# Spreading the per-token 1/rms across partitions on the TensorEngine, the scratch layout around it, and an early Sqrt on ScalarE

A Trainium2 kernel in raw Bass, reviewed for correctness before it was run.

## The reference

~~~python
import jax, jax.numpy as jnp
from jax import lax
import numpy as np
D_MODEL = 1024
BATCH = 1
SEQ = 1024
DEPTH = 2
N_MIXERS = 3
POOL_WINDOWS = (2, 4, 8, 16)
POOL_GROUPS = len(POOL_WINDOWS)
POOL_GROUP_DIM = D_MODEL // POOL_GROUPS
SGU_CHUNK = 128
SGU_WIDTH = D_MODEL
SGU_HEAD_DIM = 128
SGU_HEADS = SGU_WIDTH // SGU_HEAD_DIM
MLA_HEADS = 16
MLA_Q_LORA = 256
MLA_KV_LORA = 128
MLA_NOPE = 128
MLA_ROPE = 64
MLA_V = 128
ROPE_THETA = 10000.0
Q_BLOCK = 128
D_FF = 4 * D_MODEL
RMS_EPS = 1e-6
LN_EPS = 1e-5
MAX_POS_OFFSET = 4096
N_POOL_LAYERS = len(range(0, DEPTH, N_MIXERS))
N_SGU_LAYERS = len(range(1, DEPTH, N_MIXERS))
N_MLA_LAYERS = len(range(2, DEPTH, N_MIXERS))
def rmsnorm(x, g):
    xf = x.astype(jnp.float32)
    y = xf * lax.rsqrt(jnp.mean(xf * xf, axis=-1, keepdims=True) + RMS_EPS)
    return (y * g.astype(jnp.float32)).astype(x.dtype)
def layernorm(x, g, b):
    xf = x.astype(jnp.float32)
    mu = jnp.mean(xf, axis=-1, keepdims=True)
    xc = xf - mu
    var = jnp.mean(xc * xc, axis=-1, keepdims=True)
    y = xc * lax.rsqrt(var + LN_EPS)
    return (y * g.astype(jnp.float32) + b.astype(jnp.float32)).astype(x.dtype)
def modulate(h, shift, scale):
    return h * (1.0 + scale[:, None, :]) + shift[:, None, :]
def pool_mixer(h, w, scale):
    B_, S_, _ = h.shape
    hf = h.astype(jnp.float32).reshape(B_, S_, POOL_GROUPS, POOL_GROUP_DIM)
    cs = jnp.cumsum(hf, axis=1)
    cs = jnp.concatenate([jnp.zeros_like(cs[:, :1]), cs], axis=1)
    t = jnp.arange(S_, dtype=jnp.float32)
    outs = []
    for gi, win in enumerate(POOL_WINDOWS):
        csg = cs[:, :, gi]
        upper = csg[:, 1:]
        lower = jnp.concatenate([jnp.zeros_like(csg[:, :win - 1]), csg[:, :S_ - win + 1]], axis=1)
        count = jnp.minimum(t + 1.0, float(win))[None, :, None]
        outs.append((upper - lower) / count - hf[:, :, gi])
    pooled = jnp.stack(outs, axis=2).astype(h.dtype)
    y = jnp.einsum('bsgc,gcd->bsgd', pooled, w).reshape(B_, S_, D_MODEL)
    return y * scale
def sgu_mixer(h, w_in, ln_g, ln_b, w_s, b_s, w_out):
    B_, S_, _ = h.shape
    z = jax.nn.gelu(h @ w_in, approximate=False)
    u, v = jnp.split(z, 2, axis=-1)
    v = layernorm(v, ln_g, ln_b)
    nc = S_ // SGU_CHUNK
    v = v.reshape(B_, nc, SGU_CHUNK, SGU_HEADS, SGU_HEAD_DIM)
    mask = jnp.tril(jnp.ones((SGU_CHUNK, SGU_CHUNK), dtype=bool))
    ws = jnp.where(mask[None], w_s, 0)
    mixed = jnp.einsum('hts,bnshc->bnthc', ws, v) + b_s.T[None, None, :, :, None]
    gated = u * mixed.reshape(B_, S_, SGU_WIDTH)
    return gated @ w_out
def apply_rope(x, cos, sin):
    x1, x2 = jnp.split(x, 2, axis=-1)
    return jnp.concatenate([x1 * cos - x2 * sin, x2 * cos + x1 * sin], axis=-1)
def mla_mixer(h, positions, w_dq_dkv, q_norm_g, kv_norm_g, w_uq, w_ukv, w_o):
    B_, S_, _ = h.shape
    lat = h @ w_dq_dkv
    c_q, c_kv, k_rope = jnp.split(lat, [MLA_Q_LORA, MLA_Q_LORA + MLA_KV_LORA], axis=-1)
    c_q = rmsnorm(c_q, q_norm_g)
    c_kv = rmsnorm(c_kv, kv_norm_g)
    q = (c_q @ w_uq).reshape(B_, S_, MLA_HEADS, MLA_NOPE + MLA_ROPE)
    q_nope, q_rope = jnp.split(q, [MLA_NOPE], axis=-1)
    kv = (c_kv @ w_ukv).reshape(B_, S_, MLA_HEADS, MLA_NOPE + MLA_V)
    k_nope, v = jnp.split(kv, [MLA_NOPE], axis=-1)
    inv_freq = ROPE_THETA ** (-jnp.arange(0, MLA_ROPE, 2, dtype=jnp.float32) / MLA_ROPE)
    ang = positions.astype(jnp.float32)[..., None] * inv_freq
    cos, sin = jnp.cos(ang), jnp.sin(ang)
    q_rope = apply_rope(q_rope.astype(jnp.float32), cos[:, :, None], sin[:, :, None]).astype(h.dtype)
    k_rope = apply_rope(k_rope.astype(jnp.float32), cos, sin).astype(h.dtype)
    sm_scale = (MLA_NOPE + MLA_ROPE) ** -0.5
    nb = S_ // Q_BLOCK
    def to_blocks(t):
        return jnp.moveaxis(t.reshape(B_, nb, Q_BLOCK, *t.shape[2:]), 1, 0)
    k_idx = jnp.arange(S_)
    def attend_block(args):
        qn, qr, blk = args
        s = jnp.einsum('bqhd,bkhd->bhqk', qn, k_nope, preferred_element_type=jnp.float32)
        s = s + jnp.einsum('bqhr,bkr->bhqk', qr, k_rope, preferred_element_type=jnp.float32)
        q_idx = blk * Q_BLOCK + jnp.arange(Q_BLOCK)
        causal = k_idx[None, :] <= q_idx[:, None]
        s = jnp.where(causal[None, None], s * sm_scale, -1e30)
        p = jax.nn.softmax(s, axis=-1).astype(v.dtype)
        return jnp.einsum('bhqk,bkhd->bqhd', p, v)
    out = lax.map(attend_block, (to_blocks(q_nope), to_blocks(q_rope), jnp.arange(nb)))
    out = jnp.moveaxis(out, 0, 1).reshape(B_, S_, MLA_HEADS * MLA_V)
    return out @ w_o
def sq_relu_mlp(h, w1, w2):
    return jnp.square(jax.nn.relu(h @ w1)) @ w2
def first_inputs(seed: int = 0) -> dict:
    key = jax.random.key(seed)
    ks = jax.random.split(key, 32)
    f32 = jnp.float32
    def nrm(k, shape, std):
        return jax.random.normal(k, shape, f32) * std
    def gain(k, shape):
        return 1.0 + 0.1 * jax.random.normal(k, shape, f32)
    x = jax.random.normal(ks[0], (BATCH, SEQ, D_MODEL), f32)
    c = jax.random.normal(ks[1], (BATCH, D_MODEL), f32)
    offset = jax.random.randint(ks[2], (BATCH, 1), 0, MAX_POS_OFFSET, dtype=jnp.int32)
    positions = (offset + jnp.arange(SEQ, dtype=jnp.int32)[None, :]).astype(jnp.int32)
    return {
        'x': x,
        'c': c,
        'positions': positions,
        'ada_w': nrm(ks[3], (DEPTH, D_MODEL, 6 * D_MODEL), 0.5 * D_MODEL ** -0.5),
        'ada_b': nrm(ks[4], (DEPTH, 6 * D_MODEL), 0.02),
        'norm_mix_g': gain(ks[5], (DEPTH, D_MODEL)),
        'norm_mlp_g': gain(ks[6], (DEPTH, D_MODEL)),
        'pool_w': nrm(ks[7], (N_POOL_LAYERS, POOL_GROUPS, POOL_GROUP_DIM, POOL_GROUP_DIM), POOL_GROUP_DIM ** -0.5),
        'pool_scale': gain(ks[8], (N_POOL_LAYERS, D_MODEL)),
        'sgu_w_in': nrm(ks[9], (N_SGU_LAYERS, D_MODEL, 2 * SGU_WIDTH), D_MODEL ** -0.5),
        'sgu_ln_g': gain(ks[10], (N_SGU_LAYERS, SGU_WIDTH)),
        'sgu_ln_b': nrm(ks[11], (N_SGU_LAYERS, SGU_WIDTH), 0.02),
        'sgu_w_s': nrm(ks[12], (N_SGU_LAYERS, SGU_HEADS, SGU_CHUNK, SGU_CHUNK), SGU_CHUNK ** -0.5),
        'sgu_b_s': gain(ks[13], (N_SGU_LAYERS, SGU_HEADS, SGU_CHUNK)),
        'sgu_w_out': nrm(ks[14], (N_SGU_LAYERS, SGU_WIDTH, D_MODEL), SGU_WIDTH ** -0.5),
        'mla_w_dq_dkv': nrm(ks[15], (N_MLA_LAYERS, D_MODEL, MLA_Q_LORA + MLA_KV_LORA + MLA_ROPE), D_MODEL ** -0.5),
        'mla_q_norm_g': gain(ks[16], (N_MLA_LAYERS, MLA_Q_LORA)),
        'mla_kv_norm_g': gain(ks[17], (N_MLA_LAYERS, MLA_KV_LORA)),
        'mla_w_uq': nrm(ks[18], (N_MLA_LAYERS, MLA_Q_LORA, MLA_HEADS * (MLA_NOPE + MLA_ROPE)), MLA_Q_LORA ** -0.5),
        'mla_w_ukv': nrm(ks[19], (N_MLA_LAYERS, MLA_KV_LORA, MLA_HEADS * (MLA_NOPE + MLA_V)), MLA_KV_LORA ** -0.5),
        'mla_w_o': nrm(ks[20], (N_MLA_LAYERS, MLA_HEADS * MLA_V, D_MODEL), (MLA_HEADS * MLA_V) ** -0.5),
        'mlp_w1': nrm(ks[21], (DEPTH, D_MODEL, D_FF), D_MODEL ** -0.5),
        'mlp_w2': nrm(ks[22], (DEPTH, D_FF, D_MODEL), D_FF ** -0.5),
        'final_g': gain(ks[23], (D_MODEL,)),
    }
def first_block(x, c, positions, ada_w, ada_b, norm_mix_g, norm_mlp_g, pool_w, pool_scale,
              sgu_w_in, sgu_ln_g, sgu_ln_b, sgu_w_s, sgu_b_s, sgu_w_out,
              mla_w_dq_dkv, mla_q_norm_g, mla_kv_norm_g, mla_w_uq, mla_w_ukv, mla_w_o,
              mlp_w1, mlp_w2, final_g):
    c_act = jax.nn.silu(c)
    for i in range(DEPTH):
        mod = c_act @ ada_w[i] + ada_b[i]
        sh1, sc1, g1, sh2, sc2, g2 = jnp.split(mod, 6, axis=-1)
        h = modulate(rmsnorm(x, norm_mix_g[i]), sh1, sc1)
        kind, j = i % N_MIXERS, i // N_MIXERS
        if kind == 0:
            y = pool_mixer(h, pool_w[j], pool_scale[j])
        elif kind == 1:
            y = sgu_mixer(h, sgu_w_in[j], sgu_ln_g[j], sgu_ln_b[j], sgu_w_s[j], sgu_b_s[j], sgu_w_out[j])
        else:
            y = mla_mixer(h, positions, mla_w_dq_dkv[j], mla_q_norm_g[j], mla_kv_norm_g[j],
                          mla_w_uq[j], mla_w_ukv[j], mla_w_o[j])
        x = x + g1[:, None, :] * y
        h = modulate(rmsnorm(x, norm_mlp_g[i]), sh2, sc2)
        x = x + g2[:, None, :] * sq_relu_mlp(h, mlp_w1[i], mlp_w2[i])
    return rmsnorm(x, final_g)
DEPTH_2 = 1
GRID_W = 64
HEAD_DIM = 64
D_MIX = D_MODEL
A_HEADS = 8
A_KV_HEADS = 2
B_HEADS = 8
A_WIDTH = A_HEADS * HEAD_DIM
A_KV_WIDTH = A_KV_HEADS * HEAD_DIM
B_WIDTH = B_HEADS * HEAD_DIM
SPLITS = (A_WIDTH, A_KV_WIDTH, A_KV_WIDTH, A_WIDTH, B_WIDTH, B_WIDTH, B_WIDTH, B_WIDTH)
D_IN = sum(SPLITS)
AXIS_DIM = HEAD_DIM // 2
ROPE_PAIRS = AXIS_DIM // 2
NA_KH = 8
NA_KW = 16
NA_COL_BLOCK = 16
NA_BAND = NA_COL_BLOCK + NA_KW
EPS = 1e-6
def _rmsnorm(x, gain):
    x32 = x.astype(jnp.float32)
    y = x32 * lax.rsqrt(jnp.mean(x32 * x32, axis=-1, keepdims=True) + EPS)
    return (y * gain.astype(jnp.float32)).astype(x.dtype)
def _axial_rope_tables(seq, dtype):
    t = jnp.arange(seq, dtype=jnp.int32)
    row = (t // GRID_W).astype(jnp.float32)
    col = (t % GRID_W).astype(jnp.float32)
    inv = ROPE_THETA ** (-jnp.arange(ROPE_PAIRS, dtype=jnp.float32) * (2.0 / AXIS_DIM))
    ang_r = row[:, None] * inv[None, :]
    ang_c = col[:, None] * inv[None, :]
    ang = jnp.concatenate([ang_r, ang_r, ang_c, ang_c], axis=-1)
    return jnp.cos(ang)[:, None, :].astype(dtype), jnp.sin(ang)[:, None, :].astype(dtype)
def _rotate_half_axial(x):
    shp = x.shape
    xr = x.reshape(shp[:-1] + (2, 2, ROPE_PAIRS))
    x1 = xr[..., 0, :]
    x2 = xr[..., 1, :]
    return jnp.stack([-x2, x1], axis=-2).reshape(shp)
def _gqa_blocked(q, k, v):
    b, s, h, d = q.shape
    hk = k.shape[2]
    g = h // hk
    nb = s // Q_BLOCK
    qb = q.reshape(b, nb, Q_BLOCK, hk, g, d).transpose(1, 0, 2, 3, 4, 5)
    scale = d ** -0.5
    def block(qi):
        sc = jnp.einsum('bqkgd,bskd->bkgqs', qi, k).astype(jnp.float32) * scale
        p = jax.nn.softmax(sc, axis=-1).astype(v.dtype)
        return jnp.einsum('bkgqs,bskd->bqkgd', p, v)
    o = lax.map(block, qb)
    return o.transpose(1, 0, 2, 3, 4, 5).reshape(b, s, h * d)
def _neighbourhood_attn(q, k, v, rpb):
    b, s, h, d = q.shape
    rows = s // GRID_W
    kh = min(NA_KH, rows)
    n_cb = GRID_W // NA_COL_BLOCK
    qg = q.reshape(b, rows, GRID_W, h, d)
    kg = k.reshape(b, rows, GRID_W, h, d)
    vg = v.reshape(b, rows, GRID_W, h, d)
    c = np.arange(GRID_W)
    col_start = np.clip(c - NA_KW // 2, 0, GRID_W - NA_KW)
    band_start = np.clip(np.arange(n_cb) * NA_COL_BLOCK - NA_KW // 2, 0, GRID_W - NA_BAND)
    band_cols = band_start[:, None] + np.arange(NA_BAND)[None, :]
    qc = c.reshape(n_cb, NA_COL_BLOCK)
    qcs = col_start.reshape(n_cb, NA_COL_BLOCK)
    kc = band_cols[:, None, :]
    col_valid = (kc >= qcs[..., None]) & (kc < qcs[..., None] + NA_KW)
    col_idx = np.clip(kc - qc[..., None] + (NA_KW - 1), 0, 2 * NA_KW - 2)
    rpb_col = rpb[:, :, col_idx]
    mask = jnp.asarray(col_valid[:, :, None, :])
    scale = d ** -0.5
    def row_block(args):
        r, q_row = args
        r0 = jnp.clip(r - kh // 2, 0, rows - kh)
        k_rows = lax.dynamic_slice_in_dim(kg, r0, kh, axis=1)
        v_rows = lax.dynamic_slice_in_dim(vg, r0, kh, axis=1)
        k_band = jnp.take(k_rows, band_cols, axis=2)
        v_band = jnp.take(v_rows, band_cols, axis=2)
        qb = q_row.reshape(b, n_cb, NA_COL_BLOCK, h, d)
        sc = jnp.einsum('bjqhd,bkjchd->bhjqkc', qb, k_band).astype(jnp.float32) * scale
        row_idx = r0 + jnp.arange(kh) - r + (NA_KH - 1)
        bias = rpb_col[:, row_idx].transpose(0, 2, 3, 1, 4)
        sc = jnp.where(mask, sc + bias.astype(jnp.float32), -jnp.inf)
        p = jax.nn.softmax(sc, axis=(-2, -1)).astype(v.dtype)
        o = jnp.einsum('bhjqkc,bkjchd->bjqhd', p, v_band)
        return o.reshape(b, GRID_W, h * d)
    o = lax.map(row_block, (jnp.arange(rows), qg.transpose(1, 0, 2, 3, 4)))
    return o.transpose(1, 0, 2, 3).reshape(b, s, h * d)
def second_inputs(seed: int = 0) -> dict:
    key = jax.random.key(seed)
    ks = jax.random.split(key, 9)
    x = jax.random.normal(ks[0], (BATCH, SEQ, D_MODEL), jnp.float32)
    norm_gain = 1.0 + 0.02 * jax.random.normal(ks[1], (DEPTH_2, D_MODEL), jnp.float32)
    w_in = jax.random.normal(ks[2], (DEPTH_2, D_MODEL, D_IN), jnp.float32) * D_MODEL ** -0.5
    q_norm_a = 1.0 + 0.02 * jax.random.normal(ks[3], (DEPTH_2, HEAD_DIM), jnp.float32)
    k_norm_a = 1.0 + 0.02 * jax.random.normal(ks[4], (DEPTH_2, HEAD_DIM), jnp.float32)
    na_rpb = 0.02 * jax.random.normal(ks[5], (DEPTH_2, B_HEADS, 2 * NA_KH - 1, 2 * NA_KW - 1), jnp.float32)
    w_out = jax.random.normal(ks[6], (DEPTH_2, D_MIX, D_MODEL), jnp.float32) * D_MIX ** -0.5
    final_norm_gain = 1.0 + 0.02 * jax.random.normal(ks[7], (D_MODEL,), jnp.float32)
    return {"x": x, "norm_gain": norm_gain, "w_in": w_in, "q_norm_a": q_norm_a,
            "k_norm_a": k_norm_a, "na_rpb": na_rpb, "w_out": w_out,
            "final_norm_gain": final_norm_gain}
def second_block(x, norm_gain, w_in, q_norm_a, k_norm_a, na_rpb, w_out, final_norm_gain):
    b, s, _ = x.shape
    cos, sin = _axial_rope_tables(s, x.dtype)
    split_at = [int(v) for v in np.cumsum(SPLITS)[:-1]]
    for l in range(DEPTH_2):
        h = _rmsnorm(x, norm_gain[l])
        proj = h @ w_in[l]
        q_a, k_a, v_a, g_a, q_b, k_b, v_b, g_b = jnp.split(proj, split_at, axis=-1)
        q_a = _rmsnorm(q_a.reshape(b, s, A_HEADS, HEAD_DIM), q_norm_a[l])
        k_a = _rmsnorm(k_a.reshape(b, s, A_KV_HEADS, HEAD_DIM), k_norm_a[l])
        q_a = q_a * cos + _rotate_half_axial(q_a) * sin
        k_a = k_a * cos + _rotate_half_axial(k_a) * sin
        v_a = v_a.reshape(b, s, A_KV_HEADS, HEAD_DIM)
        o_a = _gqa_blocked(q_a, k_a, v_a) * jax.nn.silu(g_a)
        o_b = _neighbourhood_attn(q_b.reshape(b, s, B_HEADS, HEAD_DIM),
                                  k_b.reshape(b, s, B_HEADS, HEAD_DIM),
                                  v_b.reshape(b, s, B_HEADS, HEAD_DIM), na_rpb[l])
        o_b = o_b * jax.nn.silu(g_b)
        mixed = jnp.concatenate([o_a, o_b], axis=-1)
        x = x + mixed @ w_out[l]
    return _rmsnorm(x, final_norm_gain)
def setup_inputs(seed=0):
    out = dict(first_inputs(seed))
    for name, value in second_inputs(seed + 1).items():
        if name != "x":
            out[name + "_2"] = value
    return out
def reference(
    x, c, positions, ada_w, ada_b, norm_mix_g, norm_mlp_g, pool_w, pool_scale, sgu_w_in,
    sgu_ln_g, sgu_ln_b, sgu_w_s, sgu_b_s, sgu_w_out, mla_w_dq_dkv, mla_q_norm_g, mla_kv_norm_g,
    mla_w_uq, mla_w_ukv, mla_w_o, mlp_w1, mlp_w2, final_g, norm_gain_2, w_in_2, q_norm_a_2,
    k_norm_a_2, na_rpb_2, w_out_2, final_norm_gain_2,
):
    x = first_block(
        x, c, positions, ada_w, ada_b, norm_mix_g, norm_mlp_g, pool_w, pool_scale, sgu_w_in,
        sgu_ln_g, sgu_ln_b, sgu_w_s, sgu_b_s, sgu_w_out, mla_w_dq_dkv, mla_q_norm_g,
        mla_kv_norm_g, mla_w_uq, mla_w_ukv, mla_w_o, mlp_w1, mlp_w2, final_g,
    )
    return second_block(
        x, norm_gain_2, w_in_2, q_norm_a_2, k_norm_a_2, na_rpb_2, w_out_2, final_norm_gain_2,
    )
_drawn_inputs = setup_inputs
def setup_inputs(seed=0):
    import zlib
    import numpy as np
    out = dict(_drawn_inputs(seed))
    spreads = {}
    factors = {'sgu_ln_g': 4.222,
     'sgu_ln_b': 8.0,
     'sgu_b_s': 2.808,
     'norm_gain_2': 8.0,
     'q_norm_a_2': 8.0,
     'k_norm_a_2': 8.0,
     'na_rpb_2': 35.89,
     'final_norm_gain_2': 7.776}
    for name, (base, spread) in spreads.items():
        noise = np.random.default_rng([zlib.crc32(name.encode()), seed]).standard_normal(out[name].shape)
        drawn = base * np.exp(spread * noise) if base else spread * noise
        out[name] = __import__('jax').numpy.asarray(drawn.astype(out[name].dtype))
    for name, factor in factors.items():
        out[name] = (out[name] * factor).astype(out[name].dtype)
    return out
~~~

## The kernel before

This version passed the check below.

Parts that the change does not touch are left out, as marked.

~~~python
import concourse.bass as bass
import numpy as np
from concourse import mybir
F32 = mybir.dt.float32
F32R = mybir.dt.float32r
ALU = mybir.AluOpType
ACT = mybir.ActivationFunctionType
AX_X = mybir.AxisListType.X
P = 128
S = 1024
D = 1024
KT = D // P
NH = 2
H = S // NH
F = 4 * D
UC = 256
UNIT = KT * UC
CHUNKS = F // UC
FT = UC // P
MODS = 6 * KT
STAGES = 4
A_BANKS, D_BANKS = 2, 4
WINDOWS = (2, 4, 8, 16)
HD = 64
QT = S // P
GRID = 64
ROWS = S // GRID
NKH, NKW = 8, 16
SLOTS = 8
PAIR = 2 * QT
LOADED = "a unit that SyncE has loaded already"
EPS = 1e-6
LN_EPS = 1e-5
COLS = {}
# ... lines 35 to 40 left out
NCOLS = _at
# ... lines 42 to 44 left out
CONST = {}
_at = 0
for _name, _n in (("ident", P), ("tri", P), ("pairs", P), ("rot", P), ("invc", 4 * 16)):
    CONST[_name] = (_at, _at + _n)
    _at += _n
NCONST = _at
STEPS = ("start prepare ahead split weights_lo ada mods norm_pool norm pool up down values normalise_v spatial gates mix "
         "resplit spill project scale_x rotation heads v_a silu plain vals attend_start attend attend_end "
         "finish").split()
class Tally:
# ... lines 55 to 59 left out
    def __call__(self, name, more=0):
        v = self.n[name] + more
        return self.reg * self.per[name] + v if self.reg is not None and self.per.get(name) else v
    def add(self, **more):
        for name, k in more.items():
# ... lines 65 to 67 left out
    def masked(self, e):
        v = (self.n["v"] // PAIR - 4) * 4 + 2 * e + 2
        return self.reg * 4 + v if self.reg is not None else v
    def loads(self, n, first=0, ahead=0):
        v = (self.n["v"] // PAIR + 1 + ahead - first) * n
        return self.reg * (self.per["v"] // PAIR * n) + v if self.reg is not None else v
    def fill(self):
        v = self.n["u"] // STAGES + 1
        return self.reg * (self.per["u"] // STAGES) + v if self.reg is not None else v
    def loop(self, eng, count, per, body):
        start = dict(self.n)
# ... lines 79 to 85 left out
def reach(eng, sem, count):
    if not isinstance(count, int) or count > 0:
        eng.wait_ge(sem, count)
def build(nc, x_in, cols_in, const_in, ada_w, pool_w, sgu_in, sgu_ws, sgu_bs, sgu_out, w1, w2,
          rope_in, mask_in, w_in2, rpb, w_out2, out):
    top = [(nc.sbuf_base + 31) // 32 * 32]
    def sb(name, shape, dt=F32, at=None):
        size = 4 * int(np.prod(shape[1:]))
        where = top[0] if at is None else at
        if at is None:
            top[0] += (size + 31) // 32 * 32
        assert where + size <= nc.sbuf_usable_end, name
        return nc.alloc_sbuf_tensor_at(name, shape, dt, offset=where)
    cols = sb("cols", [P, NCOLS])
    const = sb("const", [P, NCONST])
    ones = sb("ones", [P, P])
    epsc = sb("epsc", [P, 3])
    c_act = sb("c_act", [P, KT])
    mod = sb("mod", [P, 2, MODS])
    gain = sb("gain", [P, 5, KT])
    pg = sb("pg", [P, KT])
    std = sb("std", [P, 4])
    std1 = sb("std1", [P, NH, 4])
    both = sb("both", [P, 4])
    g_sq = sb("g_sq", [P, KT, 2])
    rstd = sb("rstd", [P, 4])
    x_at = top[0]
    X = sb("X", [P, KT, S])
    h_at = top[0]
    Hhi = sb("Hhi", [P, KT, S], F32R)
    Hlo = sb("Hlo", [P, KT, S], F32R)
    m_at = top[0]
    Mhi = sb("Mhi", [P, 2, FT, S], F32R)
    Mlo = sb("Mlo", [P, 2, FT, S], F32R)
    Whi = sb("Whi", [P, 2, UNIT], F32R)
    Wlo = sb("Wlo", [P, 2, UNIT], F32R)
    stage = sb("stage", [P, STAGES, UNIT])
    t_at = top[0]
    TA = sb("TA", [P, 2, H])
    TB = sb("TB", [P, 2, H])
    SQ = sb("SQ", [P, 2, H])
    NB = sb("NB", [P, 4, H], at=t_at)
    diag = sb("diag", [P, H])
    SUM = sb("SUM", [P, H])
    acc_at = top[0]
    acc = sb("acc", [P, D])
    SUM2 = sb("SUM2", [P, H], at=m_at)
    Vhi = sb("Vhi", [P, 2, KT, P], F32R, at=t_at)
    Vlo = sb("Vlo", [P, 2, KT, P], F32R, at=t_at + 4 * 2 * S)
    ws = sb("ws", [P, KT, P], at=acc_at)
    bs = sb("bs", [P, KT, P])
    WShi = sb("WShi", [P, 2, P], F32R)
    WSlo = sb("WSlo", [P, 2, P], F32R)
    V = sb("V", [P, KT, D], at=m_at)
    bstat = sb("bstat", [P, KT, 2, 6], at=t_at)
    mv = sb("mv", [P, KT, 2])
    vstd = sb("vstd", [P, KT])
    vrs = sb("vrs", [P, KT])
    w_at = m_at + 32 * S
    rows = [sb(f"rows{pair}", [1, 2, D], at=where)
            for pair, where in enumerate((w_at + 4 * UNIT, w_at + 12 * UNIT, acc_at))]
    PW = sb("PW", [P, UNIT], at=acc_at)
    XN = sb("XN", [P, KT, S], at=x_at + 8 * KT * S)
    PAD = 16
    PH = sb("PH", [P, 2, PAD + S], at=m_at)
    PS = sb("PS", [P, 2, PAD + S], at=m_at + 8 * (PAD + S))
    PO = sb("PO", [P, 2, S], at=m_at + 16 * (PAD + S))
    PF = sb("PF", [P, 16], at=m_at + 24 * (PAD + S))
    QX = nc.dram_tensor("q_heads", (2, 16, HD, S), F32).ap()
    KX = nc.dram_tensor("k_heads", (2, 12, HD, S), F32).ap()
    VX = nc.dram_tensor("v_heads", (12, S, 2, HD), F32).ap()
    NF, NI = 14 * GRID, 9 * GRID
    BX = nc.dram_tensor("position_bias", (8, P, NF + NI), F32).ap()
    OH = sb("OH", [P, SLOTS, H], F32R, at=m_at)
    OL = sb("OL", [P, SLOTS, H], F32R, at=m_at + 4 * SLOTS * H)
    TA3 = sb("TA3", [P, 3, H], at=x_at + 20 * S)
    rope = sb("rope", [P, 2, S], at=acc_at)
    QN = sb("QN", [P, 2, H], at=x_at + 8 * S)
    RT = sb("RT", [P, 2, H], at=x_at + 12 * S)
    COS = sb("COS", [P, 2, H], at=t_at)
    RF = sb("RF", [P, 2, H], at=x_at + 16 * S)
    HR = sb("HR", [P, 2, 8])
    HX = sb("HX", [P, 4, P], at=t_at + 8 * S)
    VF = sb("VF", [P, NH, H], at=x_at + 26 * S)
    qg8 = sb("qg8", [P, 2])
    QS = sb("QS", [P, 2, S], F32R, at=m_at)
    KH = sb("KH", [P, 2, S], F32R, at=m_at + 8 * S)
    KL = sb("KL", [P, 2, S], F32R, at=m_at + 16 * S)
    VT = sb("VT", [P, 2, QT, P], F32R, at=m_at + 24 * S)
    bias = sb("bias", [P, 2, NF + NI], at=m_at + 32 * S)
    mask = sb("mask", [P, NF + NI], at=m_at + 32 * S + 8 * (NF + NI))
    SC = sb("biased", [P, 2, NI], at=t_at + 10 * S)
    PE_ = sb("probs", [P, 2, S], at=t_at)
# ... lines 179 to 184 left out
    OT = sb("OT", [P, 2, H], at=acc_at)
    OS = sb("OS", [P, 2, H], at=acc_at + 8 * H)
    x_saved = nc.dram_tensor("x_saved", (D, S), F32).ap()
    PS_ALL = nc.alloc_psum_tensor("banks", [P, 8, H], F32)
    A, Dn, B6, B7 = PS_ALL[:, 0:2, :], PS_ALL[:, 2:6, :], PS_ALL[:, 6, :], PS_ALL[:, 7, :]
    SB_, TP, OB = PS_ALL[:, 0:4, :], PS_ALL[:, 4:6, :], PS_ALL[:, 6:8, :]
    def col(name):
        a, b = COLS[name]
        return cols[:, a:b]
    def con(name):
        a, b = CONST[name]
        return const[:, a:b]
# ... lines 197 to 211 left out
        return r % 4 // 2 if r < 8 else r - 8
    sem = nc.alloc_semaphore
    cols_loaded, const_loaded, x_loaded = sem("cols_loaded"), sem("const_loaded"), sem("x_loaded")
    stage_in = [sem(f"stage_filled{i}") for i in range(STAGES)]
    unit_done = sem("unit_done")
    w_hi = sem("weight_hi")
    a_ready, a_free = sem("a_ready"), sem("a_free")
    d_ready, d_free = sem("d_ready"), sem("d_free")
    tb_ready = sem("tb_ready")
    ta_ready = sem("ta_ready")
    hi_done, lo_done = sem("hi_done"), sem("lo_done")
    sq_done, sum_done, stat_done = sem("square_done"), sem("sum_done"), sem("stat_done")
    g_sq_ready = sem("g_sq_ready")
    std_ready, both_ready, std1_ready = sem("std_ready"), sem("both_ready"), sem("std1_ready")
    x_rescaled = sem("x_rescaled")
    r1_own, r1_diag, r1_ready = sem("r1_own"), sem("r1_diag"), sem("r1_ready")
    rstd_own, diag_ready, rstd_ready = sem("rstd_own"), sem("diag_ready"), sem("rstd_ready")
    row_ready, row_copied = sem("row_ready"), sem("row_copied")
    pool_w_loaded, pool_w_split = sem("pool_w_loaded"), sem("pool_w_split")
    ada_half, ada_sum, mod_done = sem("ada_half"), sem("ada_sum"), sem("mod_done")
    dve_own, c_ready, set_ready = sem("dve_own"), sem("c_ready"), sem("set_ready")
    gain_ready = sem("gain_ready")
    ws_loaded, ws_masked, bs_ready = sem("ws_loaded"), sem("ws_masked"), sem("bs_ready")
    x_stored, x_back, x_back_first = sem("x_stored"), sem("x_back"), sem("x_back_first")
    bs_own, row_sum = sem("bs_own"), sem("row_sum")
    v_std, v_norm = sem("v_std"), sem("v_norm")
    mixed_own = sem("mixed_own")
    x_scaled = sem("x_scaled")
    slot_stored = [sem(f"slot_stored{i}") for i in range(SLOTS)]
    out_hi, out_lo = sem("slot_hi"), sem("slot_lo")
    rope_loaded, bias_built = sem("rope_loaded"), sem("bias_built")
    head_copied, ss_ready, sd_done = sem("head_copied"), sem("head_sums"), sem("head_std")
# ... lines 244 to 280 left out
    def walk(eng, parts):
        do = {**dict.fromkeys(STEPS, nothing), **parts}
        T = Tally()
# ... lines 284 to 456 left out
    with block:
        @block.sync
        def _(sync):
# ... lines 460 to 468 left out
            def norm_pool(T):
                for u in range(24):
                    if u == 4:
                        for k in range(KT):
                            sync.dma_start(X[:, k, :], x_in[k * P:(k + 1) * P, :]).then_inc(x_loaded, 16)
                        sync.dma_start(const[:], const_in).then_inc(const_loaded, 16)
                    if u == 8:
                        sync.dma_start(PW[:].rearrange("p (a n) -> p a n", a=KT), src_pool).then_inc(pool_w_loaded, 16)
# ... lines 477 to 486 left out
            def spatial(T):
# ... lines 488 to 490 left out
                sync.dma_start(bs[:].rearrange("p h t -> p (h t)"),
                               bass.AP(sgu_bs.tensor, 0, [[0, P], [1, KT * P]])).then_inc(ws_loaded, 16)
            def resplit(T):
                sync.wait_ge(x_stored, 16 * KT * T("sp"))
# ... lines 495 to 582 left out
        def _(pool):
            def start(T):
                nc.gpsimd.memset(ones[:], 1.0).then_inc(set_ready, 1)
                nc.gpsimd.memset(epsc[:, 0:1], EPS).then_inc(set_ready, 1)
                nc.gpsimd.memset(epsc[:, 1:2], LN_EPS).then_inc(set_ready, 1)
                nc.gpsimd.memset(epsc[:, 2:3], EPS * EPS).then_inc(set_ready, 1)
                nc.gpsimd.memset(PH[:, :, 0:PAD], 0.0).then_inc(set_ready, 1)
                nc.gpsimd.memset(PS[:, :, 0:PAD], 0.0).then_inc(set_ready, 1)
            def add_squares(T, order, i):
                hf, k = tile(order, i)
# ... lines 593 to 624 left out
            def spatial(T):
                pool.wait_ge(ws_loaded, 32)
                for h in range(KT):
                    nc.gpsimd.tensor_tensor(ws[:, h, :], ws[:, h, :], con("tri"), ALU.mult).then_inc(ws_masked, 1)
            def scale(T, u, kind):
                pool.wait_ge(rd_done, T("v", u + 1))
# ... lines 631 to 692 left out
        def _(act):
# ... lines 694 to 716 left out
            def deviation(T, order, hf, dual=False):
                act.wait_ge(set_ready, 6)
                act.wait_ge(stat_done, T("st", complete(order, hf) if dual else 2 * hf + 2))
                reach(act, rstd_own, T("n", hf))
                if dual:
                    nc.scalar.activation(std1[:, hf, :], pair_of(hf, 0), ACT.Sqrt, scale=1.0 / D,
                                         bias=epsc[:, 0:1]).then_inc(std1_ready, 1)
                    act.wait_ge(both_ready, hf + 1)
                source = both[:] if dual else stats(hf)[:, 0:4]
                nc.scalar.activation(std[:], source, ACT.Sqrt, scale=1.0 / D,
                                     bias=epsc[:, 2:3] if dual else epsc[:, 0:1]).then_inc(std_ready, 1)
            def norm_hi(T, which, n):
                hf, k = n // KT, n % KT
# ... lines 730 to 777 left out
            def norm(T, which, order):
                if order == "project":
                    deviation(T, order, 0)
                else:
                    norm_hi(T, which, 2)
                deviation(T, order, 1, which == 4)
                for n in range(3 if order == "down" else 0, 2 * KT):
                    norm_hi(T, which, n)
            def down(T, gate, par, ahead, then=None):
                if then is not None:
                    for i in range(2 * KT):
                        completed(T, "down", i, T("d", i + 1), then)
            def pool(T, then):
                down(T, None, None, None, then)
            def project(T, j, gate, first, then=None):
                if then is not None:
                    for i in range(4):
                        completed(T, "project", 4 * j + i, T("d", i + 1), then)
            def up(T, par, first):
                for hf in range(NH):
                    for f in range(FT):
                        i = hf * FT + f
                        act.wait_ge(a_ready, T("a", i + 1))
                        if first and i == 0:
                            act.wait_ge(lo_done, T("h"))
                        act.wait_ge(ta_ready, T("t", i - 1))
                        nc.scalar.activation(TB[:, i % 2, :], A[:, i % 2, :], ACT.Relu).then_inc(a_free, 1)
                        act.wait_ge(a_free, T("a", i + 1))
                        act.wait_ge(lo_done, T("h", i - 1))
                        nc.scalar.activation(TA[:, i % 2, :], TB[:, i % 2, :], ACT.Square).then_inc(ta_ready, 1)
                        act.wait_ge(ta_ready, T("t", i + 1))
# ... lines 809 to 820 left out
            def normalise_v(T):
                act.wait_ge(v_norm, 1)
                nc.scalar.activation(vstd[:], mv[:, :, 1], ACT.Sqrt, scale=1.0, bias=epsc[:, 1:2]).then_inc(v_std, 1)
            def prepare(T, j):
                act.wait_ge(v_norm, 2)
# ... lines 826 to 865 left out
            def head_std(r):
                if r >= 0:
                    act.wait_ge(ss_ready, r + 1)
                    reach(act, hx_own, r - 1)
                    nc.scalar.activation(HR[:, r % 2, :], Dn[:, 0, 0:8], ACT.Sqrt, scale=1.0 / HD,
                                         bias=epsc[:, 0:1]).then_inc(sd_done, 1)
            def head_hi(T, r, i):
                if r >= 0:
# ... lines 874 to 936 left out
        def _(dve):
# ... lines 938 to 983 left out
                nc.vector.scalar_tensor_tensor(out=gain[:, which, :], in0=mod[:, l, sc:sc + KT], scalar=1.0,
                                               in1=col(("mix_g", "mlp_g")[which % 2] + str(l)), op0=ALU.add,
                                               op1=ALU.mult).then_inc(gain_ready, 1)
            def invert(T, hf, dual=False):
                if dual:
                    dve.wait_ge(stat_done, T("st", complete("down", hf)))
                    reach(dve, std_ready, T("n", hf))
                    dve.wait_ge(std1_ready, hf + 1)
                    nc.vector.tensor_scalar(out=both[:], in0=pair_of(hf, 0), scalar1=EPS, scalar2=None,
                                            op0=ALU.mult).then_inc(dve_own, 1)
                    own[0] += 1
                    dve.wait_ge(dve_own, own[0])
                    nc.vector.tensor_tensor(both[:], both[:], pair_of(hf, 1), ALU.add) \
                        .then_inc(both_ready, 1)
                dve.wait_ge(std_ready, T("n", hf + 1))
                reach(dve, diag_ready, T("n", hf))
                nc.vector.reciprocal(rstd[:], std[:]).then_inc(rstd_own, 1)
                dve.wait_ge(rstd_own, T("n", hf + 1))
                reach(dve, rstd_ready, T("n", hf))
                if T.n["n"] == 0:
                    dve.wait_ge(const_loaded, 16)
                for t in range(4):
                    ins = nc.vector.tensor_scalar(out=diag[:, t * P:(t + 1) * P], in0=con("ident"),
                                                  scalar1=rstd[:, t:t + 1], scalar2=None, op0=ALU.mult)
                ins.then_inc(diag_ready, 1)
            def norm_pool(T):
                for hf, bank in enumerate((B7, B6)):
                    invert(T, hf)
                    dve.wait_ge(rstd_ready, T("n", hf + 1))
                    for k in range(KT):
                        nc.vector.tensor_tensor(XN[:, k, half(hf)], X[:, k, half(hf)], bank,
                                                ALU.mult).then_inc(tb_ready, 1)
                dve.wait_ge(pool_w_loaded, 16)
                dve.wait_ge(w_hi, 1)
                nc.vector.tensor_tensor(Wlo[:, 0, :], PW[:], Whi[:, 0, :].bitcast(F32),
                                        ALU.subtract).then_inc(pool_w_split, 1)
                mods0(T, 0)
                T.add(mod=1)
                make_gain(T, 0)
                dve.wait_ge(set_ready, 6)
                for k in range(KT):
                    dve.wait_ge(ta_ready, T("t", 2 * k + 2))
# ... lines 1026 to 1036 left out
                    chained(nc.vector.tensor_tensor(PF[:], last[:, PAD:PAD + 16],
                                                    con("invc")[:, group * 16:(group + 1) * 16], ALU.mult))
                    nc.vector.tensor_tensor(PO[:, k % 2, 0:16], PF[:], PH[:, k % 2, PAD:PAD + 16],
                                            ALU.subtract).then_inc(po_ready, 1)
# ... lines 1041 to 1057 left out
            def norm_scaled(T, which, n):
                hf, k = n // KT, n % KT
                if k == 0:
                    dve.wait_ge(rstd_ready, T("n", hf + 1))
                dve.wait_ge(gain_ready, T("g", 1))
                reach(dve, lo_done, T("h", n - 3))
# ... lines 1064 to 1073 left out
            def completed(T, i, then):
                if i == 0 and then != 1:
                    make_gain(T, then)
                if i == 7 and then == 1:
                    mods0(T, 2)
                    T.add(mod=1)
# ... lines 1080 to 1103 left out
            def add_to_x(T, gate, then, split_at=()):
                for hf in range(NH):
                    for k in range(KT):
# ... lines 1107 to 1112 left out
                        nc.vector.scalar_tensor_tensor(out=X[:, k, half(hf)], in0=Dn[:, i % D_BANKS, :],
                                                       scalar=gate[:, k:k + 1], in1=X[:, k, half(hf)],
                                                       op0=ALU.mult, op1=ALU.add).then_inc(d_free, 1)
                        if then is not None:
                            completed(T, i, then)
            def pool(T, then):
# ... lines 1119 to 1123 left out
            def spatial(T):
                dve.wait_ge(ws_loaded, 32)
                dve.wait_ge(row_sum, 1)
                for h in range(KT):
                    bank = (B6, B7)[h // 4]
                    nc.vector.scalar_tensor_tensor(out=bs[:, h, :], in0=bank[:, h % 4 * P:(h % 4 + 1) * P],
                                                   scalar=col("ln_b")[:, h:h + 1], in1=bs[:, h, :],
                                                   op0=ALU.mult, op1=ALU.add).then_inc(bs_ready, 1)
# ... lines 1132 to 1154 left out
            def mix(T, j):
                for h in range(2):
                    head = 2 * j + h
                    for hf in range(NH):
# ... lines 1159 to 1161 left out
                        dve.wait_ge(bs_ready, KT)
                        bank = Dn[:, i % D_BANKS, :]
                        chained(nc.vector.scalar_tensor_tensor(
                            out=bank.rearrange("p (n t) -> p n t", t=P), in0=bank.rearrange("p (n t) -> p n t", t=P),
                            scalar=col("ln_g")[:, head:head + 1],
                            in1=bs[:, head:head + 1, :].broadcast_to([P, 4, P]), op0=ALU.mult, op1=ALU.add))
                        nc.vector.tensor_tensor(X[:, head, half(hf)], bank, X[:, head, half(hf)],
                                                ALU.mult).then_inc(d_free, 1)
            def resplit(T):
                for hf in range(NH):
                    if T("sp") == 2:
                        first_rstd(T, hf)
                    for k in range(KT):
                        dve.wait_ge(hi_done, T("h", hf * KT + k + 1))
                        nc.vector.tensor_tensor(Hlo[:, k, half(hf)], X[:, k, half(hf)],
                                                Hhi[:, k, half(hf)].bitcast(F32), ALU.subtract).then_inc(lo_done, 1)
            def first_rstd(T, hf):
                reach(dve, r1_diag, hf)
                nc.vector.reciprocal(rstd[:], std1[:, hf, :]).then_inc(r1_own, 1)
                dve.wait_ge(r1_own, hf + 1)
                reach(dve, r1_ready, hf)
                for t in range(4):
                    ins = nc.vector.tensor_scalar(out=diag[:, t * P:(t + 1) * P], in0=con("ident"),
                                                  scalar1=rstd[:, t:t + 1], scalar2=None, op0=ALU.mult)
                ins.then_inc(r1_diag, 1)
            def rescale(T, j):
                for i in range(4):
                    hf, k = i // 2, FT * j + i % 2
                    dve.wait_ge(r1_ready, hf + 1)
                    nc.vector.scalar_tensor_tensor(out=X[:, k, half(hf)], in0=X[:, k, half(hf)],
                                                   scalar=col("final_g")[:, k:k + 1], in1=A[:, hf, :],
                                                   op0=ALU.mult, op1=ALU.mult).then_inc(x_rescaled, 1)
            def project(T, j, gate, first, then=None):
                if j == 0:
                    dve.wait_ge(x_back_first, 16 * FT * T("sp"))
                if j == 1:
                    dve.wait_ge(x_back, 16 * (KT - FT) * T("sp"))
                if then == 5:
                    rescale(T, j)
                    dve.wait_ge(x_rescaled, 4 * j + 4)
# ... lines 1202 to 1223 left out
            def head_invert(r):
                if r >= 0:
# ... lines 1226 to 1229 left out
                    nc.vector.tensor_copy(HX[:].rearrange("p t (h d) -> p (t h) d", d=HD),
                                          HR[:, r % 2, :].unsqueeze(2).broadcast_to([P, 8, HD])).then_inc(hx_done, 1)
            def head_norm(r):
                if r >= 0:
# ... lines 1234 to 1270 left out
            def row_maxima(T, u, kind, n):
# ... lines 1272 to 1292 left out
                reach(dve, exp_done, T("v", u - 3))
                nc.vector.tensor_reduce(neg_max[:, at:at + 1], scores, AX_X, ALU.max, negate=True).then_inc(max_done, 1)
            def invert_sum(T, u):
                dve.wait_ge(exp_done, T("v", u + 1))
# ... lines 1297 to 1332 left out
            def scale_x(T):
                invert(T, 0)
                for hf in range(NH):
                    dve.wait_ge(rstd_ready, T("n", hf + 1))
                    for k in range(KT):
                        if hf == 0 and k == 4:
                            invert(T, 1)
                        nc.vector.scalar_tensor_tensor(out=X[:, k, half(hf)], in0=X[:, k, half(hf)],
                                                       scalar=col("final2")[:, k:k + 1], in1=(B7, Dn[:, 0, :])[hf],
                                                       op0=ALU.mult, op1=ALU.mult).then_inc(x_scaled, 1)
            walk(dve, dict(start=start, prepare=prepare, ada=ada, mods=mods, weights_lo=weights_lo,
                           norm_pool=norm_pool, norm=norm, pool=pool, up=up, down=down, spatial=spatial,
                           normalise_v=normalise_v, mix=mix, resplit=resplit, project=project, scale_x=scale_x,
                           heads=heads, vals=vals, plain=plain, attend=attend, attend_end=attend_end))
        @block.tensor
        def _(pe):
            def product(out_bank, hi_lo_w, hi_lo_x, start, stop):
                (whi, wlo), (xhi, xlo) = hi_lo_w, hi_lo_x
                nc.tensor.matmul(out_bank, whi, xhi, start=start, stop=False)
                nc.tensor.matmul(out_bank, whi, xlo, start=False, stop=False)
                return nc.tensor.matmul(out_bank, wlo, xhi, start=False, stop=stop)
            def weights(T, at):
                c = T.n["c"] % 2
                return Whi[:, c, at:at + P], Wlo[:, c, at:at + P]
            def start(T):
                pe.wait_ge(set_ready, 6)
            def ada(T, l, cc, q):
                pass
            def mods(T, l, cc):
                pe.wait_ge(unit_done, T("u"))
                reach(pe, mod_done, T("mod"))
                for j in range(KT):
                    ins = nc.tensor.matmul(B6[:, j:j + 1], acc[:, j * P:(j + 1) * P], ones[:, 0:1],
                                           start=True, stop=True)
                ins.then_inc(ada_sum, 1)
            def stat(T, hf, squares, start, stop, weights=None):
                rhs = ones[:, 0:1] if weights is None else weights
                n = rhs.shape[-1]
                for t in range(4):
                    ins = nc.tensor.matmul(stats(hf)[:, n * t:n * t + n], squares[:, t * P:(t + 1) * P], rhs,
                                           start=start and t == 0, stop=stop and t == 3)
                ins.then_inc(stat_done, 1)
            def first_seven(T, order, hf):
                pe.wait_ge(sum_done, T("s", adds(order, complete(order, hf) - 1)))
                stat(T, hf, sums(order, hf), True, False)
            def eighth(T, order, hf):
                i = complete(order, hf) - 1
                pe.wait_ge(sq_done, T("q", i + 1))
                stat(T, hf, SQ[:, i % 2, :], False, True)
            def both_stats(T, i):
                hf, k = tile("down", i)
                pe.wait_ge(sq_done, T("q", i + 1))
                pe.wait_ge(g_sq_ready, 2)
                stat(T, hf, SQ[:, i % 2, :], k == 0, k == KT - 1, g_sq[:, k, :])
            def spread(T, hf, bank):
                pe.wait_ge(diag_ready, T("n", hf + 1))
                nc.tensor.matmul(bank, ones[:], diag[:], start=True, stop=True).then_inc(rstd_ready, 1)
            def completed(T, i, then):
                if i == 2:
                    reach(pe, mod_done, T("mod"))
                    reach(pe, std_ready, T("n"))
                if then == 4 and i >= 2:
                    both_stats(T, i - 2)
                elif i == 9:
                    first_seven(T, "down", 0)
                elif i == 10:
                    eighth(T, "down", 0)
                if i == 12:
                    reach(pe, tb_ready, T("b"))
                    spread(T, 0, B7)
            def ada_rows(T, cc, q):
                u = 4 * cc + q
# ... lines 1405 to 1409 left out
                for kk in range(2):
                    for h in range(2):
                        ins = nc.tensor.matmul(Dn[0:1, 2 * (cc % 2) + h, :], c_act[:, 2 * q + kk:2 * q + kk + 1],
                                               stage[:, u % STAGES, kk * D + h * H:kk * D + (h + 1) * H],
                                               start=q + kk == 0, stop=q + kk == 4)
                        if q == 3 and kk == 1 and h == 0:
                            ins.then_inc(row_ready, 1)
                ins.then_inc(unit_done, 1)
            def mods0(T, pair):
                pe.wait_ge(row_copied, 4 * pair + 4)
                reach(pe, mod_done, pair)
                for j in range(2 * KT):
                    ins = nc.tensor.matmul(A[:, 0, 2 * KT * pair + j:2 * KT * pair + j + 1],
                                           rows[pair][0:1, j // KT, j % KT * P:(j % KT + 1) * P], ones[0:1, 0:1],
                                           start=True, stop=True)
                ins.then_inc(ada_sum, 1)
            def norm_pool(T):
# ... lines 1427 to 1466 left out
            def up(T, par, first=False):
                pe.wait_ge(unit_done, T("uc"))
                for hf in range(NH):
                    for f in range(FT):
                        i = hf * FT + f
                        reach(pe, a_free, T("a", i - A_BANKS + 1))
                        for k in range(KT):
                            if first and f == 0:
                                pe.wait_ge(lo_done, T("h", hf * KT + k + 1 - 2 * KT))
                            ins = product(A[:, i % A_BANKS, :], weights(T, k * UC + f * P),
                                          (Hhi[:, k, half(hf)], Hlo[:, k, half(hf)]), k == 0, k == KT - 1)
                        ins.then_inc(a_ready, 1)
            def down(T, gate, par, ahead, then=None):
                pe.wait_ge(unit_done, T("uc"))
                for hf in range(NH):
                    for k in range(KT):
# ... lines 1483 to 1489 left out
                        ins.then_inc(d_ready, 1)
                        if then is not None:
                            completed(T, i, then)
            def spatial(T):
                pe.wait_ge(ws_masked, KT)
                pe.wait_ge(tb_ready, T("b"))
                for g, bank in enumerate((B6, B7)):
                    ins = nc.tensor.matmul(bank, ones[:], ws[:, 4 * g:4 * g + 4, :], start=True, stop=True)
                ins.then_inc(row_sum, 1)
            def values(T, j):
                pe.wait_ge(unit_done, T("uc"))
                c = T.n["c"] % 2
                for i in range(KT):
                    reach(pe, a_free, T("a", i - A_BANKS + 1))
                    for k in range(KT):
# ... lines 1505 to 1507 left out
                        out_bank, w = A[:, i % A_BANKS, 0:UC], slice(k * UC, (k + 1) * UC)
                        nc.tensor.matmul(out_bank, Hhi[:, k, tok], Whi[:, c, w], start=k == 0, stop=False)
                        nc.tensor.matmul(out_bank, Hhi[:, k, tok], Wlo[:, c, w], start=False, stop=False)
                        ins = nc.tensor.matmul(out_bank, Hlo[:, k, tok], Whi[:, c, w], start=False, stop=k == KT - 1)
                    ins.then_inc(a_ready, 1)
            def mix(T, j):
                for h in range(2):
                    pe.wait_ge(lo_done, T("h", 2 * h - 2))
                    for hf in range(NH):
                        i = 2 * h + hf
                        reach(pe, d_free, T("d", i - D_BANKS + 1))
                        for n in range(4):
                            ins = product(Dn[:, i, n * P:(n + 1) * P], (Vhi[:, h, 4 * hf + n, :], Vlo[:, h, 4 * hf + n, :]),
                                          (WShi[:, h, :], WSlo[:, h, :]), True, True)
                        ins.then_inc(d_ready, 1)
            def first_rstd(hf):
                pe.wait_ge(r1_diag, hf + 1)
                nc.tensor.matmul(A[:, hf, :], ones[:], diag[:], start=True, stop=True).then_inc(r1_ready, 1)
            def project(T, j, gate, first, then=None):
                pe.wait_ge(unit_done, T("uc"))
                for i in range(4):
                    hf, f = i // 2, i % 2
                    if then == 5 and first and f == 0:
                        first_rstd(hf)
                    reach(pe, d_free, T("d", i - D_BANKS + 1))
                    for k in range(KT):
                        if first and f == 0:
                            pe.wait_ge(lo_done, T("h", hf * KT + k + 1 - 2 * KT))
                        ins = product(Dn[:, i, :], weights(T, k * UC + f * P),
                                      (Hhi[:, k, half(hf)], Hlo[:, k, half(hf)]), k == 0, k == KT - 1)
                    ins.then_inc(d_ready, 1)
                    if then is not None and 4 * j + i == 14:
                        reach(pe, std_ready, T("n"))
                        pe.wait_ge(bs_ready, KT)
                        if then == 5:
                            pe.wait_ge(x_rescaled, 2 * KT)
                        first_seven(T, "project", 0)
                    if then is not None and 4 * j + i == 15:
                        eighth(T, "project", 0)
            def scale_x(T):
# ... lines 1548 to 1573 left out
            def head_sum(T, r):
                if r >= 0:
# ... lines 1576 to 1579 left out
                    for t in range(4):
                        ins = nc.tensor.matmul(Dn[:, 0, 2 * t:2 * t + 2], TB[:, r % 2, t * P:(t + 1) * P],
                                               con("pairs")[:, 0:P:HD], start=True, stop=True)
                    ins.then_inc(ss_ready, 1)
            def head_spread(r):
                if r >= 0:
                    pe.wait_ge(hx_done, r + 1)
                    reach(pe, qn_done, r)
                    for t in range(4):
                        ins = nc.tensor.matmul(B6[:, t * P:(t + 1) * P], HX[:, t, :], con("ident"),
                                               start=True, stop=True)
                    ins.then_inc(hs_ready, 1)
            def rotate(r):
                if r >= 0:
                    pe.wait_ge(qn_done, r + 1)
                    reach(pe, rf_done, r)
                    nc.tensor.matmul(B7, con("rot"), QN[:, r % 2, :], start=True, stop=True).then_inc(rot_ready, 1)
            def plain(T, what, head):
                project(T, 0, None, False)
# ... lines 1599 to 1605 left out
            def vals(T, head, at, n):
                pe.wait_ge(unit_done, T("uc"))
                c = T.n["c"] % 2
                for i in range(QT):
                    reach(pe, d_free, T("d", i - D_BANKS + 1))
                    if n == P:
# ... lines 1612 to 1614 left out
                        nc.tensor.transpose(Dn[:, i % D_BANKS, 0:P], VF[:, i // 4, i % 4 * P:(i % 4 + 1) * P],
                                            con("ident")).then_inc(d_ready, 1)
                        continue
                    tok, bank = slice(i * P, (i + 1) * P), Dn[:, i % D_BANKS, 0:n]
# ... lines 1619 to 1708 left out
def masks():
# ... lines 1710 to 1712 left out
    full = np.tile(valid[None, :, None, :], (2, 1, 14, 1))
    inner = np.tile(valid[None, :, None, :], (2, 1, 9, 1))
# ... lines 1715 to 1718 left out
def kernel(**inputs):
# ... lines 1720 to 1746 left out
    args = [nc.dram_tensor(k, v.shape, mybir.dt.from_np(v.dtype), kind="ExternalInput").ap() for k, v in arrays.items()]
    out = nc.dram_tensor("out_t", (D, S), F32, kind="ExternalOutput").ap()
# ... lines 1749 to 1752 left out
~~~

## The change

The row of reciprocal deviations used to be spread over all partitions by building a diagonal matrix on VectorE and multiplying it by ones. Now the TensorEngine takes each column of `rstd`, broadcast along the free dimension, as the stationary operand and the identity as the moving one. This drops the `diag` buffer, eight VectorE instructions per norm and two semaphores. ScalarE also runs a one-column Sqrt at the start of each project that feeds a norm, so that the table switch happens before the deviation needs it.

~~~diff
--- before.py
+++ after.py
@@ -99,8 +99,9 @@
     cols = sb("cols", [P, NCOLS])
     const = sb("const", [P, NCONST])
     ones = sb("ones", [P, P])
     epsc = sb("epsc", [P, 3])
+    root = sb("root", [P, 1])
     c_act = sb("c_act", [P, KT])
     mod = sb("mod", [P, 2, MODS])
     gain = sb("gain", [P, 5, KT])
     pg = sb("pg", [P, KT])
@@ -124,11 +125,10 @@
     TA = sb("TA", [P, 2, H])
     TB = sb("TB", [P, 2, H])
     SQ = sb("SQ", [P, 2, H])
     NB = sb("NB", [P, 4, H], at=t_at)
-    diag = sb("diag", [P, H])
     SUM = sb("SUM", [P, H])
-    acc_at = top[0]
+    acc_at = top[0] = t_at + 16 * S
     acc = sb("acc", [P, D])
     SUM2 = sb("SUM2", [P, H], at=m_at)
     Vhi = sb("Vhi", [P, 2, KT, P], F32R, at=t_at)
     Vlo = sb("Vlo", [P, 2, KT, P], F32R, at=t_at + 4 * 2 * S)
@@ -223,10 +223,10 @@
     sq_done, sum_done, stat_done = sem("square_done"), sem("sum_done"), sem("stat_done")
     g_sq_ready = sem("g_sq_ready")
     std_ready, both_ready, std1_ready = sem("std_ready"), sem("both_ready"), sem("std1_ready")
     x_rescaled = sem("x_rescaled")
-    r1_own, r1_diag, r1_ready = sem("r1_own"), sem("r1_diag"), sem("r1_ready")
-    rstd_own, diag_ready, rstd_ready = sem("rstd_own"), sem("diag_ready"), sem("rstd_ready")
+    r1_own, r1_ready = sem("r1_own"), sem("r1_ready")
+    rstd_own, rstd_ready = sem("rstd_own"), sem("rstd_ready")
     row_ready, row_copied = sem("row_ready"), sem("row_copied")
     pool_w_loaded, pool_w_split = sem("pool_w_loaded"), sem("pool_w_split")
     ada_half, ada_sum, mod_done = sem("ada_half"), sem("ada_sum"), sem("mod_done")
     dve_own, c_ready, set_ready = sem("dve_own"), sem("c_ready"), sem("set_ready")
@@ -789,8 +789,11 @@
                         completed(T, "down", i, T("d", i + 1), then)
             def pool(T, then):
                 down(T, None, None, None, then)
             def project(T, j, gate, first, then=None):
+                if j == 0 and then is not None:
+                    act.wait_ge(set_ready, 6)
+                    nc.scalar.activation(root[:], epsc[:, 0:1], ACT.Sqrt)
                 if then is not None:
                     for i in range(4):
                         completed(T, "project", 4 * j + i, T("d", i + 1), then)
             def up(T, par, first):
@@ -995,18 +998,10 @@
                     dve.wait_ge(dve_own, own[0])
                     nc.vector.tensor_tensor(both[:], both[:], pair_of(hf, 1), ALU.add) \
                         .then_inc(both_ready, 1)
                 dve.wait_ge(std_ready, T("n", hf + 1))
-                reach(dve, diag_ready, T("n", hf))
+                reach(dve, rstd_ready, T("n", hf))
                 nc.vector.reciprocal(rstd[:], std[:]).then_inc(rstd_own, 1)
-                dve.wait_ge(rstd_own, T("n", hf + 1))
-                reach(dve, rstd_ready, T("n", hf))
-                if T.n["n"] == 0:
-                    dve.wait_ge(const_loaded, 16)
-                for t in range(4):
-                    ins = nc.vector.tensor_scalar(out=diag[:, t * P:(t + 1) * P], in0=con("ident"),
-                                                  scalar1=rstd[:, t:t + 1], scalar2=None, op0=ALU.mult)
-                ins.then_inc(diag_ready, 1)
             def norm_pool(T):
                 for hf, bank in enumerate((B7, B6)):
                     invert(T, hf)
                     dve.wait_ge(rstd_ready, T("n", hf + 1))
@@ -1175,16 +1170,10 @@
                         dve.wait_ge(hi_done, T("h", hf * KT + k + 1))
                         nc.vector.tensor_tensor(Hlo[:, k, half(hf)], X[:, k, half(hf)],
                                                 Hhi[:, k, half(hf)].bitcast(F32), ALU.subtract).then_inc(lo_done, 1)
             def first_rstd(T, hf):
-                reach(dve, r1_diag, hf)
+                reach(dve, r1_ready, hf)
                 nc.vector.reciprocal(rstd[:], std1[:, hf, :]).then_inc(r1_own, 1)
-                dve.wait_ge(r1_own, hf + 1)
-                reach(dve, r1_ready, hf)
-                for t in range(4):
-                    ins = nc.vector.tensor_scalar(out=diag[:, t * P:(t + 1) * P], in0=con("ident"),
-                                                  scalar1=rstd[:, t:t + 1], scalar2=None, op0=ALU.mult)
-                ins.then_inc(r1_diag, 1)
             def rescale(T, j):
                 for i in range(4):
                     hf, k = i // 2, FT * j + i % 2
                     dve.wait_ge(r1_ready, hf + 1)
@@ -1384,10 +1373,17 @@
                 pe.wait_ge(sq_done, T("q", i + 1))
                 pe.wait_ge(g_sq_ready, 2)
                 stat(T, hf, SQ[:, i % 2, :], k == 0, k == KT - 1, g_sq[:, k, :])
             def spread(T, hf, bank):
-                pe.wait_ge(diag_ready, T("n", hf + 1))
-                nc.tensor.matmul(bank, ones[:], diag[:], start=True, stop=True).then_inc(rstd_ready, 1)
+                pe.wait_ge(rstd_own, T("n", hf + 1))
+                if T.n["n"] == 0:
+                    pe.wait_ge(const_loaded, 16)
+                along_columns(bank).then_inc(rstd_ready, 1)
+            def along_columns(bank):
+                for t in range(4):
+                    ins = nc.tensor.matmul(bank[:, t * P:(t + 1) * P], rstd[:, t:t + 1].broadcast_to([P, P]),
+                                           con("ident"), start=True, stop=True)
+                return ins
             def completed(T, i, then):
                 if i == 2:
                     reach(pe, mod_done, T("mod"))
                     reach(pe, std_ready, T("n"))
@@ -1520,10 +1516,10 @@
                             ins = product(Dn[:, i, n * P:(n + 1) * P], (Vhi[:, h, 4 * hf + n, :], Vlo[:, h, 4 * hf + n, :]),
                                           (WShi[:, h, :], WSlo[:, h, :]), True, True)
                         ins.then_inc(d_ready, 1)
             def first_rstd(hf):
-                pe.wait_ge(r1_diag, hf + 1)
-                nc.tensor.matmul(A[:, hf, :], ones[:], diag[:], start=True, stop=True).then_inc(r1_ready, 1)
+                pe.wait_ge(r1_own, hf + 1)
+                along_columns(A[:, hf, :]).then_inc(r1_ready, 1)
             def project(T, j, gate, first, then=None):
                 pe.wait_ge(unit_done, T("uc"))
                 for i in range(4):
                     hf, f = i // 2, i % 2
~~~

## The check

The check is the build for the chip, then a run in the instruction-level simulator with its race detector on. The run must end, and the outputs must be finite and agree with the reference within bounds. The ways it can end:

A. it passes
B. a data race: two accesses to the same memory (SBUF, PSUM or DRAM) that nothing orders, a PSUM bank conflict among them
C. a semaphore race: a wait that different increments can meet, or an increment or clear that is not ordered with a wait and can change what the wait sees
D. deadlock or hang: instructions wait on each other for ever, whether the build finds the cycle, the simulator stops, or the run times out
E. NaN or inf turns up in an output or on the way
F. wrong values: finite, but they differ from the reference by more than the check allows
G. a read of memory that was never written or still holds another tile's data, or an access out of bounds
H. the build refuses the kernel: no space, an operand or instruction that the hardware rules do not allow, or a check of the builder such as low-precision accumulation
I. the chip stops the program with an error

## The review, before the run

**Arithmetic of the new spread.** `along_columns` computes out[m, n] = Σ_k rstd[k, t]·ident[k, n] = rstd[n, t] for every m. This is what ones × diag gave, at columns t·128+n. Each sum has one nonzero term multiplied by 1.0, so precision is unchanged. Both operands are F32.

**PSUM bits.** Four `start=True, stop=True` matmuls now fill one bank. By the Trainium skill's PSUM page, a first matmul clears status bits over the bank but leaves the data, and none of these groups accumulates afterwards. `head_spread` already fills B6 in the same way. `return ins` hands back the fourth matmul, and PE completes in order.

**`rstd`, now read by PE.** This is the main new hazard, because VectorE must not overwrite `rstd` while PE is loading it.
- `invert(hf)` runs `reach(dve, rstd_ready, T("n", hf))` before the reciprocal. With n earlier spreads, hf=0 needs n and hf=1 needs n+1, which is every earlier reader.
- PE waits on `rstd_own` ≥ n+hf+1. There is one increment per `invert`.
- `first_rstd(0)` has no effective wait. The previous reader is the second-half spread of the last norm, and VectorE has already waited for it before multiplying by that bank (`norm_scaled`, k == 0).
- `first_rstd(1)` waits for `r1_ready` ≥ 1.
- `scale_x` calls `invert(T, 0)` after `rescale`, which waited on `r1_ready` ≥ 2. The last `first_rstd` read is therefore closed.

**Deadlock.** The old `invert` also blocked on `rstd_ready` n+hf, only after the reciprocal. PE's spread 0 needs only `rstd_own` n+1, which is posted before VectorE blocks for half 1. In `resplit`, the wait on `r1_ready` for half 1 existed before, and PE meets it at i=0 of project, before the half-1 products. No new cycle appears.

**`const_loaded`.** The wait moves from VectorE to PE for n == 0. PE's first use of `ident` follows it. VectorE's later read of `invc` comes after `rstd_ready`, which PE raised after its wait, so the order is transitive. The DMA does not depend on anything that newly waits on PE.

**Scratch layout.** TA, TB and SQ occupy 0–12288 bytes from `t_at`. `SUM` moves from 14336 to 12288, and `acc_at` stays at 16·S = 16384.
- `Vlo[:, 1]` covers 12288–16384, so it overlapped both the old and the new place. Its PE reads finish before project produces any square.
- `SC` covers 10240–14848. It now shares all of SUM's 2048 bytes, where before it shared 512. SUM's next write on Pool follows `sq_done`, which follows the project's `d_free` on VectorE, which follows every SC write and maximum. ScalarE's exp reads precede its squares in program order.

**Space.** `root` costs 32 bytes, and the 2048 freed bytes become a hole. The visible buffers come to about 222 KiB plus a few small ones, so there is little slack, but 32 bytes should fit.

**`root`.** It reads `epsc` after `set_ready` 6 and is never read. Its two writes are on ScalarE, with many semaphore round trips between them. Sqrt of 1e-6 is finite.

**Stationary operand with step 0.** `rstd[:, t:t+1].broadcast_to([P, P])` keeps partitions in dim 0 and has a zero free step. That is an ordinary element step by the Trainium skill's SBUF page, which asks only that dim 0 step by one row. Moving operands here are already strided (`con("pairs")[:, 0:P:HD]`).

**Removed names.** Every visible use of `diag`, `diag_ready` and `r1_diag` is gone.

**Least trust.** The `rstd` handover between VectorE and PE, above all across the switch from `spread` to `first_rstd` and back. Next come the tight SBUF total and the broadcast weights.

Chances: A 90%, B 3%, C 0.5%, D 1.5%, E 0.5%, F 1%, G 0.5%, H 2.5%, I 0.5%.
Forecast: A.

## The result

The version passed the check. It also gave the right result on a Trainium2 chip.

## Which parts matter

Each of these was run through the same check:

- the change without its part at lines 227 to 793 (from `r1_own, r1_diag, r1_ready = sem("r1_own"), sem("r1_diag"), sem("r1_rea`) of the kernel before: passed the check

## Why

No run isolates the new spread. One part was left out on its own: the semaphore declarations and the early Sqrt (lines 227 to 793 of the kernel before). That version passed too, so the check does not need the early Sqrt. For the rest, the visible code is the explanation.

**`rstd` between VectorE and PE.** Before, VectorE copied `rstd` into `diag`, and PE read `diag`. Now PE reads `rstd` itself, so VectorE may write it again only after PE has finished reading. The change orders this by putting `reach(dve, rstd_ready, T("n", hf))` ahead of `nc.vector.reciprocal(rstd[:], std[:])`. Call the number of spreads in earlier norms n. Half 0 then needs n and half 1 needs n+1, so half 1 waits for the spread of half 0. In the other direction, `pe.wait_ge(rstd_own, T("n", hf + 1))` makes PE wait for the matching reciprocal. `rstd_ready` rises only on the fourth matmul, and PE finishes its matmuls in order. Had the wait stayed after the reciprocal, no wait in `invert` on the spread itself would have kept the second reciprocal from overwriting columns still being loaded; VectorE's earlier wait on `rstd_ready` for half 0, in `norm_scaled` at k == 0 and in the loops of `norm_pool` and `scale_x`, would have (not run).

**The switch to `first_rstd` and back.** `reach(dve, r1_ready, hf)` waits for nothing at hf = 0. What closes the gap is earlier: `norm_scaled` waits on `rstd_ready` at k == 0 of each half. On the way back, `invert` does not look at `r1_ready` at all. `rescale` does, with `dve.wait_ge(r1_ready, hf + 1)`, which reaches 2, and it stands before `scale_x` on the same engine.

**No cycle.** The wait on `rstd_ready` now holds back the increment of `rstd_own` for half 1. The visible waiters on that value are the spread of half 1, which PE issues after that of half 0, and the ScalarE write of `std` for the next norm. Half 0 needs only n+1, which is posted already.

**The constant.** `con("ident")` is now read by PE, and `pe.wait_ge(const_loaded, 16)` moved with it. VectorE reads `con("invc")` after its own wait on `rstd_ready`, so that read is still ordered behind the load. Dropping the wait on VectorE without adding it on PE would, as far as the printed lines show, have left the first spread unordered with the load (not run).

**Layout.** TA, TB and SQ end at `t_at` + 12288. SUM now fills 12288 to 14336, and `acc_at = top[0] = t_at + 16 * S` keeps the next buffer at 16384. `Vlo` ends exactly there. With the old `acc_at = top[0]`, the base would have become 14336, and the last 2048 bytes of `Vlo` would have overlapped `ws` (not run).

**Numbers.** Each output is rstd[n, t] times 1.0 plus zeros, the same value as ones times `diag`. Four `start=True` matmuls share a bank, but none accumulates. As the review noted, such a flag clears status bits and leaves the data in place.

The evidence does not settle how much SBUF is left after the 32 bytes of `root`, nor whether the change saves time. It does not show the order of accesses in the left-out lines except through the pass.

## On a chip

The version also gave the right result on a Trainium2 chip, so correctness there rests on that stated run. A simulator pass alone leaves open the cost of the table switch that the early Sqrt is placed to hide; the Trainium skill's ScalarE activation page puts a switch at about 2.66 µs, and no timing is shown.

## The review in hindsight

The forecast was right. The deciding step was to treat `rstd` as a buffer that PE now reads in place of VectorE, and to count the moved wait for both halves: "hf=0 needs n and hf=1 needs n+1, which is every earlier reader". It then looked past `invert` at the two places where the local wait does not cover the reuse, and closed them with `norm_scaled` and with `rescale`.

It also worked out the new overlap of SUM with `SC` and `Vlo` in bytes, and named the wait on `const_loaded` that moved to another engine.

One place rested on less. The SBUF total was closed with "32 bytes should fit", without the allocator's end, which the printed lines do not give; the earlier version's pass shows that the old total fitted, not that 32 bytes more would. The layout paragraph also noted that `acc_at` stays at 16·S without saying that this line is what keeps `Vlo` and `ws` apart.

## What to carry to other kernels

When an intermediate copy is removed and another engine reads the source directly, move the reuse wait ahead of the source's next write, and check every other writer of that source, here `first_rstd` as well as `invert`. Move input waits, such as the one for a loaded constant, to the engine that now reads first, and check that every other reader of that input is still ordered behind the load. When a buffer is removed from a running allocation, recompute the ends of all overlays that were placed by fixed offset.
